# A change to a kernel

A Trainium2 kernel in Tile. Each change is traced through the code before it is run; then its result is given, and at the end why.

## The inputs

From the reference program:

~~~python
D_MODEL = 1024
BATCH = 1
SEQ = 256
DEPTH = 1
MLSTM_HEADS = 4
MLSTM_HEAD_DIM = 256
MLSTM_WIDTH = MLSTM_HEADS * MLSTM_HEAD_DIM
MLSTM_CONV = 4
MLSTM_CHUNK = 64
MOBA_HEADS = 8
MOBA_HEAD_DIM = 128
MOBA_WIDTH = MOBA_HEADS * MOBA_HEAD_DIM
MOBA_BLOCK = 256
MOBA_TOPK = 3
MOBA_Q_CHUNK = 32
NUM_BUCKETS = 32
REL_MAX_DISTANCE = 128
D_FF = 2816
FFN_CONV = 3
ALPHA = (2 * DEPTH) ** 0.25
BETA = (8 * DEPTH) ** -0.25
LN_EPS = 1e-5
SPLIT_SIZES = (MLSTM_WIDTH, MLSTM_WIDTH, MLSTM_WIDTH, MLSTM_WIDTH,
               MLSTM_HEADS, MLSTM_HEADS,
               MOBA_WIDTH, MOBA_WIDTH, MOBA_WIDTH,
               D_MODEL, D_MODEL)
N_IN = 4 * MLSTM_WIDTH + 2 * MLSTM_HEADS + 3 * MOBA_WIDTH + 2 * D_MODEL
MLSTM_V_START = 2 * MLSTM_WIDTH
MLSTM_F_START = 4 * MLSTM_WIDTH + MLSTM_HEADS
MOBA_V_START = 4 * MLSTM_WIDTH + 2 * MLSTM_HEADS + 2 * MOBA_WIDTH
kernel_name = "hybrid_mlstm_moba_convffn_deepnorm"
~~~

The reference program's inputs, by name, type and shape:

~~~text
x: float32 [1, 256, 1024]
w_in: float32 [1, 1024, 9224]
b_in: float32 [1, 9224]
conv_qk: float32 [1, 4, 2048]
mlstm_norm: float32 [1, 1024]
rel_bias: float32 [32, 8]
w_branch_a: float32 [1, 1024, 1024]
w_branch_b: float32 [1, 1024, 1024]
w_out: float32 [1, 1024, 1024]
ln1_g: float32 [1, 1024]
ln1_b: float32 [1, 1024]
w_up: float32 [1, 1024, 5632]
conv_ffn: float32 [1, 3, 5632]
w_down: float32 [1, 2816, 1024]
ln2_g: float32 [1, 1024]
ln2_b: float32 [1, 1024]
~~~

## The kernel

This version passes the check below. Parts that the changes do not touch are left out, as marked.

~~~python
import math
from contextlib import ExitStack
import numpy as np
import concourse.bass as bass
import concourse.tile as tile
from concourse import mybir
from concourse._compat import with_exitstack
F32 = mybir.dt.float32
F32R = mybir.dt.float32r
BF16 = mybir.dt.bfloat16
AF = mybir.ActivationFunctionType
ALU = mybir.AluOpType
PSUM = bass.MemoryType.PSUM
DRAM = bass.MemoryType.DRAM
P = 128
S = 256
D = 1024
KT = D // P
NG = 4
D_FF = 2816
NF = D_FF // P
NB = 32
REL_MAX = 128
ALPHA = 2.0 ** 0.25
EPS = 1e-5
ATT_SCALE = 128.0 ** -0.5
NEG = -1.0e30
LTOE = 384
WCOLS = KT * 264 + 64
V_BQM, V_BKM, V_BQB, V_BKB, V_BVB, V_BGA, V_BGB = 0, 8, 16, 24, 32, 40, 48
V_CQK, V_NORM, V_LN1G, V_LN1B, V_CFF = 56, 120, 128, 136, 144
NV = V_CFF + 3 * 2 * NF
O_QM, O_KM, O_VM, O_O, O_I, O_F = 0, 1024, 2048, 3072, 4096, 4100
O_QB, O_KB, O_VB, O_GA, O_GB = 4104, 5128, 6152, 7176, 8200
def chunk_order():
# ... lines 36 to 44 left out
    order += [("up", 20), ("up", 21), ("dn", 8), ("dn", 9), ("dn", 10)]
    assert sum(k == "up" for k, _ in order) == NF and sum(k == "dn" for k, _ in order) == NF // 2
    return order
def shift(kind, i):
    if kind in ("vm", "vb", "o"):
        return 48
    if kind in ("wa", "wb"):
        return 56
    if kind == "dn":
        return 40
    return 0 if kind == "wo" else 16
class Kernel:
    def __init__(self, ctx, tc, wst, wif, xt, x, vec, rows, bif, rel, ident, onehot, out):
        self.ctx, self.tc, self.nc = ctx, tc, tc.nc
        self.wst, self.wif_d, self.xt_d, self.x_d, self.vec_d = wst, wif, xt, x, vec
        self.rows_d, self.bif_d, self.rel_d = rows, bif, rel
        self.ident_d, self.onehot_d, self.out = ident, onehot, out
        self.order = chunk_order()
        self.raw, self.w, self.extra = {}, {}, {}
        self.evac, self.side_pe, self.side_elem, self.mixed = {}, {}, {}, {}
    def load(self, s):
        if s >= len(self.order):
            return
        t = self.stream.tile([P, 2048], F32, tag="raw", name=f"raw{s}", bufs=3)
        self.nc.sync.dma_start(t, self.wst[s])
        self.raw[s] = t
    def split_into(self, wh, wl, raw):
        self.nc.scalar.copy(wh, raw)
        self.nc.vector.tensor_sub(wl, raw, wh.bitcast(F32))
    def split(self, s):
        for f in self.split_parts(s):
            f()
    def split_parts(self, s):
        if s >= len(self.order) or s in self.w:
            return []
        raw = self.raw.pop(s)
        if s in self.extra:
            wh, wl = self.extra.pop(s)
            a = 8
        else:
            wh = self.stream.tile([P, WCOLS], F32R, tag="wh", name=f"wh{s}", bufs=3)
            wl = self.stream.tile([P, WCOLS], F32R, tag="wl", name=f"wl{s}", bufs=3)
            a = shift(*self.order[s])
        e, z, n, _ = odd(*self.order[s])
        wh, wl = (t[:, a - e:a + 2048 + z] for t in (wh, wl))
        edges = sorted({0, 256 if e else 0, 2048 if self.order[s][0] == "up" and self.order[s][1] >= 6 else 1024, 2048 - n, 2048})
        cuts = [(*(t[:, self.col(s, b):self.col(s, b) + d - b] for t in (wh, wl)), raw[:, b:d])
                for b, d in zip(edges, edges[1:])]
        self.w[s] = (wh, wl)
        return [lambda c=c: self.split_into(*c) for c in cuts]
    def col(self, s, c):
        e, z, n, _ = odd(*self.order[s])
        return c + (e if c >= 256 else 0) + (z if c >= 2048 - n else 0)
    def mm3(self, ps, ah, al, bh, bl, start, stop, first=None):
        mm = self.nc.tensor.matmul
        mm(ps, ah if first is None else first, bh, start=start, stop=False)
        mm(ps, ah, bl, start=False, stop=False)
        mm(ps, al, bh, start=False, stop=stop)
    def mm_feat(self, s, ps, xh, xl, mid=None):
        wh, wl = self.w.pop(s)
        _, _, n, first = odd(*self.order[s])
        ks = list(range(KT))
        for i, j in enumerate((1, 0) if first and n == P else (0, 1)):
            if i and mid:
                mid()
            js = ks[-1:] + ks[:-1] if first and 256 - n <= j * P else ks
            for k in js:
                a = self.col(s, k * 256 + j * P)
                self.mm3(ps[:, j, :], wh[:, a:a + P], wl[:, a:a + P], xh[:, k, :], xl[:, k, :], k == js[0],
                         k == js[-1])
    def mm_tok(self, s, ps, xh, xl, toks=(0, 1), kouter=False, ks=range(KT), first=None):
        todo = [(k, t) for k in ks for t in toks] if kouter else [(k, t) for t in toks for k in ks]
        for k, t in todo:
            c = slice(t * P, (t + 1) * P)
            a = self.col(s, k * 256)
            wh, wl = (w[:, a:a + 256] for w in self.w[s])
            self.mm3(ps[t], xh[:, k, c], xl[:, k, c], wh, wl, k == 0, k == KT - 1,
                     first if (k, t) == todo[0] else None)
    def ps_main(self, name):
        return self.psum.tile([P, 2, 256], F32, tag="mm", name=name, bufs=3)
    def ps_side(self, shape, name):
        return self.psum.tile(shape, F32, tag="sd", name=name, bufs=5)
    def run(self):
        tc, nc, ctx = self.tc, self.nc, self.ctx
        const = ctx.enter_context(tc.tile_pool(name="const", bufs=1))
        self.stream = ctx.enter_context(tc.tile_pool(name="stream", bufs=3))
        self.psum = ctx.enter_context(tc.tile_pool(name="psum", bufs=1, space=PSUM))
        dram = ctx.enter_context(tc.tile_pool(name="dram", bufs=1, space=DRAM))
        self.const = const
        ctx.enter_context(tc.manual_schedule())
        y_cm = tc.tile_pool(name="y", bufs=1, side="right")
        yp = y_cm.__enter__()
        mix_cm = tc.tile_pool(name="mix", bufs=1)
        mp = mix_cm.__enter__()
        self.yp, self.mp = yp, mp
        pre_cm = tc.tile_pool(name="pre", bufs=1)
        self.xp = xp = pre_cm.__enter__()
        warm = xp.tile([P, 512], BF16, name="warm")
        nc.vector.memset(warm, 0.0)
        wps = self.ps_side([P, 512], "warm_ps")
        for i in range(8):
            nc.tensor.matmul(wps, warm[:, :P], warm, start=True, stop=True)
        xraw = xp.tile([P, KT, S], F32, tag="xraw", name="xraw")
        xth = mp.tile([P, KT, S], F32R, name="xth")
        xtl = mp.tile([P, KT, S], F32R, name="xtl")
        self.xth, self.xtl = xth, xtl
        bo = xp.tile([P, D], F32, name="bo")
        self.bvm = mp.tile([P, D], F32, name="bvm")
        bif = xp.tile([P, 8], F32, name="bif")
        ident = const.tile([P, P], F32, name="ident")
        vec = const.tile([P, NV], F32, name="vec")
        rel = xp.tile([NB, 8], F32, name="rel")
        onehot = xp.tile([NB, LTOE], F32, name="onehot")
        self.wif = xp.tile([P, KT, 8], F32, name="wif")
        self.xfirst = mp.tile([P, P + 16], F32R, name="xfirst")[:, 16:]
        sga = yp.tile([P, KT, S], F32, name="sga")
        self.sg = {"ga": sga, "gb": yp.tile([P, KT, S], F32, name="sgb")}
        self.yah = yp.tile([P, KT, S], F32R, name="yah")
        self.yal = yp.tile([P, KT, S], F32R, name="yal")
        self.ybh = yp.tile([P, KT, S], F32R, name="ybh")
        self.ybl = yp.tile([P, KT, S], F32R, name="ybl")
        self.sigo = sigo = mp.tile([P, 2, D], F32, name="sigo")
        self.ident, self.vec = ident, vec
        raw = [self.stream.tile([P, 2048], F32, tag="raw", name=f"raw{s}", bufs=3) for s in range(2)]
        raw += [self.sg["gb"].rearrange("p k s -> p (k s)"), sigo.rearrange("p k s -> p (k s)")]
        whl = [tuple(self.stream.tile([P, WCOLS], F32R, tag=n, name=f"{n}{s}", bufs=3) for n in ("wh", "wl"))
               for s in (0, 2, 3)]
        whl.insert(1, tuple(t.rearrange("p k s -> p (k s)") for t in (self.yah, self.yal)))
        whl[2], whl[3] = (tuple(t[:, 48:48 + KT * 264] for t in whl[s]) for s in (2, 3))
        brow = sga[0:1, :, :].rearrange("p k s -> p (k s)")
        dma = nc.sync.dma_start
        cut = [(k // 4, slice(k % 4 * 512, k % 4 * 512 + 512)) for k in range(KT)]
        pieces = {0: 1, 1: 1, 2: 1, 3: 1, 4: 2, 6: 2}
        for k, (s, c) in enumerate(cut):
            dma(xraw[:, k], self.xt_d[:, k])
            for t in (2, 3, s) if k < 2 else (2, s, 3):
                if t == s:
                    dma(raw[s][:, c], self.wst[s, :, c])
                elif k in pieces:
                    d = slice(k * 256, (k + pieces[k]) * 256)
                    dma(raw[t][:, d], self.wst[t, :, d])
                if t == 3 and k == 0:
                    dma(self.wif, self.wif_d)
            if k == 3:
                dma(brow.rearrange("p (a d) -> p a d", a=2), self.rows_d[0:2, :].unsqueeze(0))
                dma(bif, self.bif_d.to_broadcast([P, 8]))
        nc.gpsimd.partition_broadcast(bo, brow[:, 0:D])
        nc.gpsimd.partition_broadcast(self.bvm, brow[:, D:2 * D])
        for t, d in ((rel, self.rel_d), (onehot, self.onehot_d), (ident, self.ident_d), (vec, self.vec_d)):
            nc.gpsimd.dma_start(t, d)
        v3 = [t.rearrange("p (k f) -> p k f", k=KT) for t in whl[3]]
        for k, (s, c) in enumerate(cut):
            self.split_into(xth[:, k], xtl[:, k], xraw[:, k])
            if k == 0:
                nc.gpsimd.tensor_copy(self.xfirst, xth[:, 0, 0:P])
            n = pieces.get(k, 0)
            d = slice(k * 256, (k + n) * 256)
            if n:
                self.split_into(whl[2][0][:, d], whl[2][1][:, d], raw[2][:, d])
            if k >= 2:
                self.split_into(whl[s][0][:, c], whl[s][1][:, c], raw[s][:, c])
            if k == 0:
                self.split_into(v3[0][:, :, 256:264], v3[1][:, :, 256:264], self.wif)
            if n:
                self.split_into(*(t[:, k:k + n, 0:256] for t in v3),
                                raw[3][:, d].rearrange("p (k f) -> p k f", k=n))
            if k < 2:
                self.split_into(whl[s][0][:, c], whl[s][1][:, c], raw[s][:, c])
        rh, rl = (xp.tile([NB, 8], F32R, name=f"rel{n}") for n in "hl")
        oneh = self.ybl.rearrange("p k s -> p (k s)")[0:NB, 0:LTOE]
        self.split_into(rh, rl, rel)
        nc.scalar.copy(oneh, onehot)
        self.step_o(whl, bo)
        for s in range(4, 9):
            if s == 7:
                self.split(4)
            self.load(s)
        g = nc.gpsimd
        self.hl = {n: (mp.tile([P, 2, S], F32R, name=n + "h"), mp.tile([P, 2, S], F32R, name=n + "l"))
                   for n in ("qm", "km", "kb")}
        self.qb = [mp.tile([P, 2, P], d, name=f"qb{n}") for n, d in (("h", F32R), ("l", F32R), ("f", F32))]
        self.kbf = mp.tile([P, 2, P], F32, name="kbf")
        self.vb = [mp.tile([P, S], d, name=f"vb{n}") for n, d in (("h", F32R), ("l", F32R), ("f", F32))]
        self.vmh = mp.tile([P, 2, 258], F32R, name="vmh")
        self.vml = mp.tile([P, 2, 258], F32R, name="vml")
        g.memset(self.vmh[:, :, 256:258].bitcast(F32), 1.0)
        g.memset(self.vml[:, :, 256:258].bitcast(F32), 0.0)
        self.cbuf = mp.tile([P, 2, S + 3], F32, name="cbuf")
        g.memset(self.cbuf[:, :, 0:3], 0.0)
        self.nM = mp.tile([P, S], F32, name="nM")
        self.nMb = mp.tile([P, S], F32, name="nMb")
        self.toe = mp.tile([P, 2, S], F32, name="toe")
        self.cv = {n: mp.tile([P, 2, S], F32, name="cv" + n) for n in ("qm", "km")}
        self.ones4 = xp.tile([4, 2 * S], F32, name="ones4")
        g.memset(self.ones4[:, 0:S], 1.0)
        g.memset(self.ones4[:, S:2 * S], 0.0)
        self.mhalf = const.tile([P, 2], F32, name="mhalf")
        g.memset(self.mhalf, -0.5)
        N = len(self.order)
        self.start_g = {}
        for s, (kind, i) in enumerate(self.order):
            if kind == "qm":
                self.start_g[i] = s
        self.pst = {}
        self.rel_bias_expand((rh, rl), oneh)
        self.gates_schedule(bif)
        for gi in range(NG):
            self.group_schedule(gi)
        self.bands = [dram.tile([2, P * LTOE], F32, name=f"band{i}") for i in range(NG)]
        self.table = dram.tile([8, LTOE], F32, name="table")
        self.mrows = dram.tile([4, S], F32, name="mrows")
        att_cm = tc.tile_pool(name="att", bufs=1)
        post_cm = tc.tile_pool(name="post", bufs=1)
        mg_cm = tc.tile_pool(name="merged", bufs=1)
        ffn_cm = tc.tile_pool(name="ffn", bufs=1)
        ahead_cm = tc.tile_pool(name="ahead", bufs=1, side="right")
# ... lines 261 to 264 left out
        for s, (kind, i) in list(enumerate(self.order))[4:]:
# ... lines 266 to 268 left out
            if s == first["wa"]:
# ... lines 270 to 274 left out
                self.mgh = mg.tile([P, KT, S], F32R, name="mgh")
                self.mgl = mg.tile([P, KT, S], F32R, name="mgl")
            if s == first["wo"]:
# ... lines 278 to 280 left out
                for j in range(2):
                    self.extra[first["up"] + j] = tuple(
                        zp.tile([P, 2112], F32R, name=f"ahead{n}{j}") for n in "hl")
            if s == first["up"]:
# ... lines 285 to 287 left out
                self.fp.tile([P, 24], F32, name="gap")
            late = s == first["up"]
            self.elem_work(s, [] if late else self.split_parts(s + 2))
            self.load(s + 5)
            if s in (first["wo"], first["wo"] + 1):
# ... lines 293 to 302 left out
    def elem_work(self, s, split=()):
        work = self.evac.pop(s - 1, [])
        work = (list(work) if isinstance(work, (list, tuple)) else [work]) + self.side_elem.pop(s, [])
        work = self.mixed.pop(s, lambda w: w)(work)
        split = list(split)
        for f in work:
            if f is not None:
                f()
            elif split:
                split.pop(0)()
        for f in split:
            f()
    def open_att(self, ap):
        self.ap = ap
        self.pt = [(ap.tile([P, 2, P], F32R, name=f"pth{i}"), ap.tile([P, 2, P], F32R, name=f"ptl{i}"),
                    ap.tile([P, P], F32, name=f"ptf{i}")) for i in range(2)]
    def copy_band(self, g):
        self.nc.gpsimd.dma_start(self.bands[g].rearrange("h (p c) -> h p c", p=P),
                                 self.table[2 * g:2 * g + 2, :].unsqueeze(1).to_broadcast([2, P, LTOE]))
    def load_band(self, g):
        src = self.bands[g][:, 127:127 + P * (LTOE - 1)].rearrange("h (p c) -> p h c", c=LTOE - 1)
        self.nc.gpsimd.dma_start(self.toe, src[:, :, 0:S])
    def step_o(self, whl, bo):
        nc = self.nc
        mm = nc.tensor.matmul
        banks = [[self.ps_side([P, 512], f"ps_o0{t}") for t in "ab"]]
        banks += [[t.rearrange("p a b -> p (a b)")[:, 0:n] for t in (self.ps_main(f"ps_o{c}a"),
# ... lines 330 to 332 left out
        def rows(k):
            a, b = (t[:, k % 4 * 512:k % 4 * 512 + 512] for t in whl[k // 4])
            for i, n in ((1, 256), (2, 264), (0, 0)) if k < 2 else ((1, 256), (0, 0), (2, 264)):
                yield (banks[i], *((t[:, k * n:k * n + n] for t in whl[i + 1]) if i else (a, b)))
        for k in range(KT):
            def go(ps, x, w, start, stop):
                for t in range(2):
                    mm(ps[t], x[:, k, t * P:(t + 1) * P], w, start=start and k == 0, stop=stop and k == KT - 1)
            for ps, wh, wl in rows(k):
                go(ps, self.xth, wh, True, False)
                go(ps, self.xtl, wh, False, False)
                go(ps, self.xth, wl, False, True)
        cols = [slice(0, 512), slice(512, 768), slice(768, D)]
        def add(i, t):
            c = cols[i]
            nc.vector.tensor_add(self.sigo[:, t, c], banks[i][t][:, 0:c.stop - c.start], bo[:, c])
        def sig(i):
            so = self.sigo[:, :, cols[i]]
            nc.scalar.activation(so, so, AF.Sigmoid)
        self.o_sums = [lambda i=i, t=t: add(i, t) for i in (2, 1) for t in range(2)]
        self.evac[3] = [lambda t=t: add(0, t) for t in range(2)] + [None, None]
        self.side_elem.setdefault(5, []).extend([lambda i=i: sig(i) for i in range(3)])
    def step_conv(self, s, n, g):
        nc = self.nc
        ps = self.ps_main(f"ps_{n}{g}")
        self.mm_feat(s, ps, self.xth, self.xtl)
        vb = (V_BQM if n == "qm" else V_BKM) + 2 * g
        ct = (0 if n == "qm" else 8) + 2 * g
        buf, cv = self.cbuf, self.cv[n]
        vec = self.vec
        def tap(t, j):
            c = V_CQK + t * 16 + ct + j
            return vec[:, c:c + 1]
        def taps():
            for j in range(2):
                nc.scalar.activation(buf[:, j, 3:], ps[:, j, :], AF.Identity, bias=vec[:, vb + j:vb + j + 1])
            for j in range(2):
                nc.vector.tensor_scalar(cv[:, j, :], buf[:, j, 3:], tap(3, j), None, op0=ALU.mult)
            for t in (2, 1, 0):
                for j in range(2):
                    nc.vector.scalar_tensor_tensor(cv[:, j, :], buf[:, j, t:t + S], tap(t, j), cv[:, j, :],
                                                   op0=ALU.mult, op1=ALU.add)
        def act():
            for m in ("qm", "km"):
                nc.scalar.activation(self.cv[m], self.cv[m], AF.Silu)
            for m in ("qm", "km"):
                self.split_into(*self.hl[m], self.cv[m])
        self.evac[s] = [taps, None, None, act] if n == "km" else [taps]
    def step_qm(self, s, g, *a):
        self.step_conv(s, "qm", g)
    def step_km(self, s, g, *a):
        self.step_conv(s, "km", g)
    def step_qb(self, s, g, *a):
        ps = self.ps_main(f"ps_qb{g}")
        self.mm_feat(s, ps, self.xth, self.xtl)
        h, l, f = self.qb
        self.evac[s] = lambda: self.split_heads(ps, V_BQB + 2 * g, slice(P, S), h, l, f)
    def step_kb(self, s, g, *a):
        ps = self.ps_main(f"ps_kb{g}")
        self.mm_feat(s, ps, self.xth, self.xtl)
        h, l = self.hl["kb"]
        self.evac[s] = lambda: self.split_heads(ps, V_BKB + 2 * g, slice(0, S), h, l, self.kbf)
    def split_heads(self, ps, voff, part, h, l, f):
        nc = self.nc
        bias = [self.vec[:, voff + j:voff + j + 1] for j in range(2)]
        for j in range(2):
            nc.scalar.activation(h[:, j, :], ps[:, j, part], AF.Identity, bias=bias[j])
        for j in range(2):
            nc.scalar.activation(f[:, j, :], ps[:, j, 0:P], AF.Identity, bias=bias[j])
        for j in range(2):
            nc.vector.scalar_tensor_tensor(l[:, j, :], ps[:, j, part], bias[j], h[:, j, :].bitcast(F32),
                                           op0=ALU.add, op1=ALU.subtract)
    def step_vm(self, s, g, *a):
        nc = self.nc
        ps = self.ps_main(f"ps_vm{g}")
        self.mm_tok(s, [ps[:, 0, :], ps[:, 1, :]], self.xth, self.xtl, first=self.xfirst)
        tmp = self.mp.tile([P, 2, 256], F32, tag="vtmp", name=f"vtmp{g}")
        def add():
            row = self.bvm[:, g * 256:(g + 1) * 256].unsqueeze(1).to_broadcast([P, 2, 256])
            nc.vector.tensor_add(tmp, ps, row)
        def cut():
            self.split_into(self.vmh[:, :, 0:256], self.vml[:, :, 0:256], tmp)
        self.evac[s] = [add, cut]
    def step_vb(self, s, g, *a):
        nc = self.nc
        ps = self.ps_main(f"ps_vb{g}")
        self.mm_tok(s, [ps[:, 0, :], ps[:, 1, :]], self.xth, self.xtl)
        h, l, f = self.vb
        def evac():
            self.split_into(h, l, ps[:, 0, :])
            nc.scalar.copy(f, ps[:, 1, :])
        self.evac[s] = evac
    def step_gate(self, s, n, g, voff):
        nc = self.nc
        ps = self.ps_main(f"ps_{n}{g}")
        self.mm_feat(s, ps, self.xth, self.xtl)
        def evac():
            for j in range(2):
                b = self.vec[:, voff + 2 * g + j:voff + 2 * g + j + 1]
                nc.scalar.activation(self.sg[n][:, 2 * g + j, :], ps[:, j, :], AF.Identity, bias=b)
        self.evac[s] = evac
    def step_ga(self, s, g, *a):
        self.step_gate(s, "ga", g, V_BGA)
    def step_gb(self, s, g, *a):
        self.step_gate(s, "gb", g, V_BGB)
    def rel_bias_expand(self, rel, onehot):
        nc = self.nc
        st = {}
        def pe():
            ps = self.ps_side([8, LTOE], "ps_rel")
            for i, r in enumerate(rel):
                nc.tensor.matmul(ps, r, onehot, start=i == 0, stop=i == 1)
            st["ps"] = ps
        def elem():
            ev = self.xp.tile([8, LTOE], F32, name="ev")
            nc.vector.tensor_scalar(ev, st["ps"], 1.0 / ATT_SCALE, None, op0=ALU.mult)
            nc.vector.memset(ev[:, 256:LTOE], NEG)
            nc.gpsimd.dma_start(self.table, ev)
            self.copy_band(0)
            self.load_band(0)
        self.side_pe.setdefault(3, []).append(pe)
        self.side_elem.setdefault(4, []).append(elem)
    def gates_schedule(self, bif):
        nc, mp = self.nc, self.xp
        st = {}
        v = nc.vector
        def e0():
            gt = mp.tile([P, 2, 8], F32, name="gt")
            for t in range(2):
                v.tensor_add(gt[:, t, :], self.psg[t][:, 256:264], bif)
            st["gt"] = gt
        def p0():
            ps = self.ps_side([4, 2, S], "ps_gt")
            for w in range(2):
                for t in range(2):
                    nc.tensor.transpose(ps[:, w, t * P:(t + 1) * P], st["gt"][:, t, 4 * w:4 * w + 4], self.ident)
            st["ps"] = ps
        def e1():
            ps = st["ps"]
            big = mp.tile([P, KT, S], F32, tag="xraw", name="gates")
            fs, t1, F, G, M, nFM, nM = (big[0:4, k, :] for k in range(7))
            v.tensor_copy(fs, ps[:, 1, :])
            v.scalar_tensor_tensor(t1, fs, -1.0, fs, op0=ALU.mult, op1=ALU.min)
            nc.scalar.activation(t1, t1, AF.Exp)
            nc.scalar.activation(t1, t1, AF.Ln, bias=1.0)
            st["g"] = fs, t1, F, G, M, nFM, nM
        def e1b():
            fs, t1, F, G, M, nFM, nM = st["g"]
            one = self.ones4[:, 0:S]
            v.scalar_tensor_tensor(fs, fs, 0.0, t1, op0=ALU.min, op1=ALU.subtract)
            v.tensor_tensor_scan(F, one, fs, 0.0, op0=ALU.mult, op1=ALU.add)
        def e1c():
            fs, t1, F, G, M, nFM, nM = st["g"]
            v.tensor_sub(G, st["ps"][:, 0, :], F)
            v.tensor_tensor_scan(M, self.ones4[:, S:2 * S], G, 0.0, op0=ALU.max, op1=ALU.max)
        def e1d():
            fs, t1, F, G, M, nFM, nM = st["g"]
            v.tensor_scalar(self.nM[0:4, :], M, -1.0, None, op0=ALU.mult)
            v.scalar_tensor_tensor(nFM, F, -1.0, M, op0=ALU.mult, op1=ALU.subtract)
            st.update(G=G, nFM=nFM)
            nc.sync.dma_start(self.mrows, self.nM[0:4, :])
        def p1():
            ps = self.ps_side([P, 2, 2, 4], "ps_gc")
            for w, n in enumerate(("G", "nFM")):
                for t in range(2):
                    nc.tensor.transpose(ps[:, w, t, :], st[n][:, t * P:(t + 1) * P], self.ident[0:4, 0:4])
            st["gc"] = ps
        def e2():
            self.gcol = self.const.tile([P, 2, 4], F32, name="gcol")
            self.floor = self.const.tile([P, 2, 4], F32, name="floor")
            nc.scalar.copy(self.gcol, st["gc"][:, 0])
            self.floor_exp = lambda: nc.scalar.activation(self.floor, st["gc"][:, 1], AF.Exp)
        b = self.start_g[0]
        self.gate_sums = e0
        self.side_pe.setdefault(b, []).append(p0)
        self.mixed[b + 1] = lambda w: w[0:1] + [None, None] + w[1:] + [e1]
        self.mixed[b + 2] = lambda w: w + [e1b, None, e1c, None, e1d]
        self.side_pe.setdefault(b + 5, []).append(p1)
        self.gate_cols = e2
    def group_schedule(self, g):
        nc = self.nc
        v, a = nc.vector, nc.scalar
        st = {}
        b = self.start_g[g]
        def row_m():
            nc.sync.dma_start(self.nMb, self.mrows[g:g + 1, :].to_broadcast([P, S]))
        def pe_s():
            qh, ql = self.hl["qm"]
            kh, kl = self.hl["km"]
            pss = self.ps_side([P, 2, S], f"pss{g}")
            for k in range(2):
                self.mm3(pss[:, 1, :], kh[:, k, 0:P], kl[:, k, 0:P], qh[:, k, :], ql[:, k, :], k == 0, k == 1)
            for k in range(2):
                nc.tensor.matmul(pss[:, 0, P:], self.cv["km"][:, k, P:], self.cv["qm"][:, k, P:],
                                 start=k == 0, stop=k == 1)
            st["pss"] = pss
        def el_w():
            if g == 0:
                self.gate_cols()
            wt = self.ap.tile([P, 3, P], F32, tag="wt", name=f"wt{g}")
            psw = self.nMb
            a.activation(wt[:, 0, :], psw[:, P:], AF.Exp, bias=self.gcol[:, 1, g:g + 1])
            a.activation(wt[:, 1:3, :], psw, AF.Exp, bias=self.gcol[:, 0, g:g + 1])
            nc.gpsimd.affine_select(wt[:, 0:2, :], wt[:, 0:2, :], pattern=[[0, 2], [1, P]], base=0,
                                    channel_multiplier=-1, compare_op=ALU.is_ge, fill=0.0)
            st["wt"] = wt
        def el_s():
            sp = st["wt"]
            src = st["pss"].rearrange("p t c -> p (t c)")[:, P:]
            v.scalar_tensor_tensor(sp.rearrange("p t c -> p (t c)"), src, 1.0 / 16.0,
                                   sp.rearrange("p t c -> p (t c)"), op0=ALU.mult, op1=ALU.mult)
            sph = self.ap.tile([P, 3, P], F32R, tag="sph", name=f"sph{g}")
            spl = self.ap.tile([P, 3, P], F32R, tag="spl", name=f"spl{g}")
            a.copy(sph, sp)
            st["sp"] = (sph, spl)
            st["spf"] = sp
        def el_s2():
            sph, spl = st["sp"]
            v.tensor_sub(spl, st["spf"], sph.bitcast(F32))
        def pe_n():
            sph, spl = st["sp"]
            n0 = self.ps_side([P, 258], f"psn0_{g}")
            n1 = self.ps_side([P, 258], f"psn1_{g}")
            vh, vl = self.vmh, self.vml
            self.mm3(n0, sph[:, 1, :], spl[:, 1, :], vh[:, 0, :], vl[:, 0, :], True, True)
            self.mm3(n1, sph[:, 2, :], spl[:, 2, :], vh[:, 0, :], vl[:, 0, :], True, False)
            self.mm3(n1, sph[:, 0, :], spl[:, 0, :], vh[:, 1, :], vl[:, 1, :], False, True)
            st["n"] = (n0, n1)
        def el_n1():
            mv = self.ap.tile([P, 2, 2], F32, tag="mv", name=f"mv{g}")
            den = self.ap.tile([P, 2], F32, tag="den", name=f"den{g}")
            scl = self.ap.tile([P, 2], F32, tag="scl", name=f"scl{g}")
            yt = self.ap.tile([P, 2, S], F32, tag="yt", name=f"yt{g}")
            bs = self.ap.tile([P, 2, 6], F32, tag="bs", name=f"bs{g}")
            n = st["n"]
            T = range(2)
# ... lines 569 to 579 left out
        def el_n1b():
            mv, den, scl, yt = st["nn"]
            n = st["n"]
            for t in range(2):
                v.scalar_tensor_tensor(yt[:, t, :], n[t][:, 0:S], mv[:, t, 0:1],
                                       self.sigo[:, t, g * S:(g + 1) * S], op0=ALU.subtract, op1=ALU.mult)
                if t == 0:
                    v.tensor_mul(scl, mv[:, :, 1], den)
            v.tensor_mul(scl, scl, den)
            v.tensor_scalar(scl, scl, EPS, None, op0=ALU.add)
            nc.gpsimd.tensor_tensor(scl, scl, self.mhalf, op=ALU.pow)
            st["yt"], st["scl"], st["den"] = yt, scl, den
        def el_n2():
            yt, scl = st["yt"], st["scl"]
            v.tensor_mul(scl, scl, st["den"])
            for t in range(2):
                a.activation(yt[:, t, :], yt[:, t, :], AF.Copy, scale=scl[:, t:t + 1])
        def pe_y():
            psy = self.ps_side([P, 2, S], f"psy{g}")
            for j in range(2):
                for t in range(2):
                    nc.tensor.transpose(psy[:, j, t * P:(t + 1) * P], st["yt"][:, t, j * P:(j + 1) * P], self.ident)
            st["psy"] = psy
        def el_y():
            for j in range(2):
                c = 2 * g + j
                gain = self.vec[:, V_NORM + c:V_NORM + c + 1]
                a.activation(self.yah[:, c, :], st["psy"][:, j, :], AF.Copy, scale=gain)
                v.scalar_tensor_tensor(self.yal[:, c, :], st["psy"][:, j, :], gain, self.yah[:, c, :].bitcast(F32),
                                       op0=ALU.mult, op1=ALU.subtract)
        def pe_l(i):
            qh, ql, qf = self.qb
            kh, kl = self.hl["kb"]
            ps = self.ps_side([P, 2, S], f"psl{g}_{i}")
            self.mm3(ps[:, 1, :], qh[:, i, :], ql[:, i, :], kh[:, i, :], kl[:, i, :], True, True)
            nc.tensor.matmul(ps[:, 0, 0:P], qf[:, i, :], self.kbf[:, i, :], start=True, stop=True)
            st["l", i] = ps
        def el_l(i):
            h = 2 * g + i
            ps = st["l", i]
            lg = self.ap.tile([P, 3, P], F32, tag="lg", name=f"lg{h}", bufs=2)
            mx = self.ap.tile([P, 2], F32, tag="mx", name=f"mx{h}", bufs=2)
            sm = self.ap.tile([P, 2], F32, tag="sm", name=f"sm{h}", bufs=2)
            seg = ((lg[:, 0, :], ps[:, 0, 0:P], self.toe[:, i, P:2 * P]),
                   (lg[:, 1:3, :].rearrange("p t c -> p (t c)"), ps[:, 1, :], self.toe[:, i, :]))
            for t, (o, p, tb) in enumerate(seg):
                v.tensor_tensor_reduce(out=o, in0=p, in1=tb, scale=ATT_SCALE, scalar=-3.0e38, op0=ALU.add, op1=ALU.max,
                                       accum_out=mx[:, t:t + 1])
# ... lines 628 to 630 left out
        def el_e(i):
            seg, mx, sm = st["m", i]
            for t, (o, p, tb) in enumerate(seg):
                a.activation(o, o, AF.Exp, bias=mx[:, t:t + 1], accum_out=sm[:, t:t + 1])
        def el_l2(i):
            seg, mx, sm = st["m", i]
            v.reciprocal(sm, sm)
            for t, (o, p, tb) in enumerate(seg):
                v.tensor_scalar(o, o, sm[:, t:t + 1], None, op0=ALU.mult)
        def pe_t(i):
            ps = self.ps_side([P, 3, P], f"pst{g}_{i}")
            for k in range(3):
                nc.tensor.transpose(ps[:, k, :], st["p", i][:, k, :], self.ident)
            st["t", i] = ps
        def el_t(i):
            th, tl, tf = self.pt[i]
            ps = st["t", i]
            self.split_into(th, tl, ps[:, 0:2, :])
            a.copy(tf, ps[:, 2, :])
        def pe_o():
            ps = self.ps_side([P, 2, S], f"pso{g}")
            vh, vl, vf = self.vb
            for i in range(2):
                th, tl, tf = self.pt[i]
                c = slice(i * P, (i + 1) * P)
                mm = nc.tensor.matmul
                mm(ps[:, i, :], vh[:, c], th, start=True, stop=False)
                mm(ps[:, i, P:], vf[:, c], tf, start=False, stop=False)
                mm(ps[:, i, :], vh[:, c], tl, start=False, stop=False)
                mm(ps[:, i, :], vl[:, c], th, start=False, stop=True)
            st["o"] = ps
        def el_o():
            ps = st["o"]
            for i in range(2):
                h = 2 * g + i
                bias = self.vec[:, V_BVB + h:V_BVB + h + 1]
                a.activation(self.ybh[:, h, :], ps[:, i, :], AF.Identity, bias=bias)
                v.scalar_tensor_tensor(self.ybl[:, h, :], ps[:, i, :], bias, self.ybh[:, h, :].bitcast(F32),
                                       op0=ALU.add, op1=ALU.subtract)
        def at(where, k, f):
            where.setdefault(b + k, []).append(f)
        if g:
            at(self.side_elem, 1, lambda: self.load_band(g))
        if g < NG - 1:
            at(self.side_elem, 6, lambda: self.copy_band(g + 1))
        o = int(g < NG - 1)
        at(self.side_elem, 3 + o, row_m)
        at(self.side_pe, 4 + o, pe_s)
        at(self.side_pe, 4 + o, lambda: pe_l(0))
        at(self.side_pe, 5 + o, lambda: pe_l(1))
        at(self.side_pe, 5 + o, pe_n)
        if o:
            self.mixed[b + 6] = lambda w: [el_w, lambda: el_l(0), w[0], lambda: el_e(0), el_s, lambda: el_l2(0),
                                           el_s2] + w[1:]
        else:
            self.mixed[b + 5] = lambda w: [w[0], el_w, lambda: el_l(0), w[1], lambda: el_e(0), el_s,
                                           lambda: el_l2(0), el_s2] + w[2:]
        if g == 0:
            at(self.side_elem, 6, lambda: self.floor_exp())
        at(self.side_pe, 6 + o, lambda: pe_t(0))
        at(self.side_pe, 6 + o, lambda: pe_t(1))
        self.mixed[b + 6 + o] = lambda w: [lambda: el_l(1), lambda: el_e(1), el_n1] + w + [lambda: el_l2(1), el_n1b]
        at(self.side_pe, 7 + o, pe_y)
        at(self.side_pe, 7 + o, pe_o)
        self.mixed[b + 7 + o] = lambda w: [lambda: el_t(0), el_n2, lambda: el_t(1)] + w
        at(self.side_elem, 8 + o, el_y)
        at(self.side_elem, 8 + o, el_o)
    def open_post(self, pp):
        nc = self.nc
        self.pp = pp
        self.xtok = pp.tile([P, 2, D], F32, name="xtok")
        nc.gpsimd.dma_start(self.xtok, self.x_d.rearrange("(t p) d -> p t d", p=P))
        self.load_ln_rows(0)
        self.x1 = pp.tile([P, 2, D], F32, name="x1")
        self.x1h = pp.tile([P, KT, S], F32R, name="x1h")
        self.x1l = pp.tile([P, KT, S], F32R, name="x1l")
    def load_ln_rows(self, i):
        self.lnrow = []
        for j in range(2):
            t = self.pp.tile([P, D], F32, tag=f"lnrow{j}", name=f"lnrow{i}{j}")
            self.nc.gpsimd.dma_start(t, self.rows_d[2 + 2 * i + j:3 + 2 * i + j, :].to_broadcast([P, D]))
            self.lnrow.append(t)
    def step_wa(self, s, c, *a):
        nc = self.nc
        ps = self.ps_main(f"ps_wa{c}")
        self.mm_feat(s, ps, self.yah, self.yal)
        def evac():
            ga = self.sg["ga"][:, 2 * c:2 * c + 2, :]
            nc.scalar.activation(ga, ga, AF.Sigmoid)
            nc.vector.tensor_mul(ga, ps, ga)
        self.evac[s] = evac
    def step_wb(self, s, c, *a):
# ... lines 723 to 725 left out
        def evac():
            ga = self.sg["ga"][:, 2 * c:2 * c + 2, :]
            gb = self.sg["gb"][:, 2 * c:2 * c + 2, :]
            h, l = self.mgh[:, 2 * c:2 * c + 2, :], self.mgl[:, 2 * c:2 * c + 2, :]
            nc.scalar.activation(gb, gb, AF.Sigmoid)
            nc.vector.tensor_mul(gb, ps, gb)
            nc.vector.tensor_add(gb, gb, ga)
            nc.scalar.copy(h, gb)
            nc.vector.tensor_sub(l, gb, h.bitcast(F32))
        self.evac[s] = evac
    def step_wo(self, s, c, *a):
        nc, v = self.nc, self.nc.vector
        if c == 0:
            self.st = [self.ln_tiles(f"1_{t}") for t in range(2)]
# ... lines 740 to 744 left out
        w0 = s - c
        def mm(t, cc, ks=range(KT)):
            self.mm_tok(w0 + cc, [self.dst[0][cc], self.dst[1][cc]], self.mgh, self.mgl, toks=(t,), ks=ks)
        def pre(t, cols, bank):
            self.ln_part(self.st[t], self.xtok[:, t, :], self.acc[t][bank], cols)
        if c == 0:
            self.mm_tok(s, [self.dst[0][0], self.dst[1][0]], self.mgh, self.mgl, kouter=True)
        elif c == 1:
            for cc in (1, 2, 3):
                mm(0, cc)
                if cc == 2:
                    pre(0, (0, 512), 0)
            def evac():
                pre(0, (512, 1024), 1)
                self.ln_scale(self.st[0])
                self.x1_tok(0)
            self.evac[s] = evac
        elif c == 2:
            mm(1, 1)
            self.w.pop(w0 + 1)
            mm(1, 2)
            self.w.pop(w0 + 2)
            self.side_pe.setdefault(s, []).append(lambda: self.x1_transpose(0, 0))
            self.evac[s] = [lambda: self.x1_split(0, 0)]
        else:
            pre(1, (0, 512), 0)
            pre(1, (512, 768), 1)
# ... lines 772 to 776 left out
            def evac():
                pre(1, (768, 1024), 2)
                self.ln_scale(self.st[1])
                self.x1_tok(1)
            self.evac[s] = evac
    def ln_tiles(self, name):
        pp = self.pp
        return {"r": pp.tile([P, D], F32, tag="lnr", name="r" + name, bufs=2),
                "bs": pp.tile([P, 3, 6], F32, tag="lnbs", name="bs" + name, bufs=2),
                "mv": pp.tile([P, 2], F32, tag="lnmv", name="mv" + name, bufs=2),
                "rs": pp.tile([P, 1], F32, tag="lnrs", name="rs" + name, bufs=2), "n": 0}
    def ln_part(self, st, res, acc, cols):
        v = self.nc.vector
        c = slice(*cols)
        v.scalar_tensor_tensor(st["r"][:, c], res[:, c], ALPHA, acc, op0=ALU.mult, op1=ALU.add)
        v.bn_stats(st["bs"][:, st["n"], :], st["r"][:, c])
        st["n"] += 1
    def ln_scale(self, st):
        nc, v = self.nc, self.nc.vector
        v.bn_aggr(st["mv"], st["bs"][:, 0:st["n"], :].rearrange("p a b -> p (a b)"))
        v.tensor_scalar(st["rs"], st["mv"][:, 1:2], EPS, None, op0=ALU.add)
        nc.gpsimd.tensor_tensor(st["rs"], st["rs"], self.mhalf[:, 0:1], op=ALU.pow)
    def ln_apply(self, out, st, cols):
        self.ln_center(st, cols)
        self.ln_gain(out, st, cols)
    def ln_center(self, st, cols):
        v = self.nc.vector
        for c in cols:
            v.scalar_tensor_tensor(st["r"][:, c], st["r"][:, c], st["mv"][:, 0:1], self.lnrow[0][:, c],
                                   op0=ALU.subtract, op1=ALU.mult)
    def ln_gain(self, out, st, cols):
        v = self.nc.vector
        for c in cols:
            v.scalar_tensor_tensor(out[:, c], st["r"][:, c], st["rs"], self.lnrow[1][:, c],
                                   op0=ALU.mult, op1=ALU.add)
    def x1_tok(self, t):
        for h in range(2):
            self.ln_apply(self.x1[:, t, :], self.st[t], [slice(h * 512 + q * 256, h * 512 + q * 256 + 256)
                                                         for q in range(2)])
    def x1_transpose(self, t, h):
        ps = self.ps_main(f"ps_t{t}{h}").rearrange("p a b -> p (a b)")
        for k in range(4):
            kk = 4 * h + k
            self.nc.tensor.transpose(ps[:, k * P:(k + 1) * P], self.x1[:, t, kk * P:(kk + 1) * P], self.ident)
        self.pst[t, h] = ps
    def x1_split(self, t, h):
        k = slice(4 * h, 4 * h + 4)
        tk = slice(t * P, (t + 1) * P)
        self.split_into(self.x1h[:, k, tk], self.x1l[:, k, tk],
                        self.pst.pop((t, h)).rearrange("p (a b) -> p a b", a=4))
    def step_up(self, s, i, *a):
# ... lines 828 to 830 left out
        if i < 2:
            for k in range(KT):
                if i == 0 and k == KT - 1:
                    self.x1_transpose(1, 0)
                for j in range(2):
                    self.mm_tok(s - i + j, [self.pt_up[j][:, t, :] for t in range(2)], self.x1h, self.x1l,
                                toks=(i,), ks=(k,))
            if i == 0:
                def trans():
                    self.x1_transpose(1, 1)
                    for h in range(2):
                        self.x1_split(1, h)
# ... lines 843 to 845 left out
            tu = self.fp.tile([P, 2, 2, S], F32, name="tu")
            def copy():
                for j in range(2):
                    self.nc.scalar.copy(tu[:, j], self.pt_up[j])
            def back():
                for j in range(2):
                    ps = self.ps_side([P, 2, S], f"ps_upT{j}")
                    for f in range(2):
                        for t in range(2):
                            self.nc.tensor.transpose(ps[:, f, t * P:(t + 1) * P], tu[:, j, t, f * P:(f + 1) * P],
                                                     self.ident)
                    self.pt_up[j] = ps
            self.evac[s] = copy
            self.back = back
            self.up_parts = [self.up_evac(j, lambda j=j: self.pt_up[j]) for j in range(2)]
            return
        ps = self.ps_main(f"ps_up{i}")
        self.mm_feat(s, ps, self.x1h, self.x1l, self.back if i == 2 else None)
        conv, gate = self.up_evac(i, lambda: ps)
        parts = [conv, None, None, gate]
        if i == 2:
# ... lines 867 to 869 left out
    def up_evac(self, i, get_ps):
        v, act, pp = self.nc.vector, self.nc.scalar, self.fp
        st = {}
        def tap(t, j):
            c = V_CFF + t * 2 * NF + j * NF + i
            return self.vec[:, c:c + 1]
        def conv():
            ps = get_ps()
            cu = st["cu"] = pp.tile([P, 2, S], F32, tag="cu", name=f"cu{i}", bufs=3)
            for j in range(2):
                act.activation(cu[:, j, :], ps[:, j, :], AF.Copy, scale=tap(2, j))
            for t in (1, 0):
                o = 2 - t
                for j in range(2):
                    v.scalar_tensor_tensor(cu[:, j, o:], ps[:, j, :S - o], tap(t, j), cu[:, j, o:],
                                           op0=ALU.mult, op1=ALU.add)
        def gate():
            cu = st["cu"]
            hh = pp.tile([P, S], F32R, tag="hh", name=f"hh{i}", bufs=6)
            hl = pp.tile([P, S], F32R, tag="hlo", name=f"hl{i}", bufs=6)
            act.activation(cu[:, 0, :], cu[:, 0, :], AF.Silu)
            v.tensor_mul(cu[:, 0, :], cu[:, 0, :], cu[:, 1, :])
            self.split_into(hh, hl, cu[:, 0, :])
            self.hid[i] = (hh, hl)
            if i == 5:
                self.load_ln_rows(1)
        return [conv, gate]
    def step_dn(self, s, d, *a):
# ... lines 898 to 903 left out
        def mm(dd, kk, t, ps, cols, fresh=0):
            w = [x.rearrange("p (k f) -> p k f", k=2)[:, kk, slice(*cols)] for x in self.w[s - d + dd]]
            k = 2 * dd + kk
            hh, hl = (x[:, t * P:(t + 1) * P] for x in self.hid[k])
            self.mm3(ps, hh, hl, w[0], w[1], k == fresh, k == NF - 1)
        def part(t, q):
            ps, cols = self.acc[t][q]
            self.ln_part(self.st[t], self.x1[:, t, :], ps, cols)
        d0 = NF // 2 - 3
        if d < d0:
# ... lines 914 to 918 left out
            return
        ks = [(d0 + i, kk) for i in range(3) for kk in range(2)]
        (p0, c0), (p1, c1) = self.acc[1]
        if d == d0:
            for k in ks:
                for q in self.acc[0]:
                    mm(*k, 0, *q)
            self.evac[s] = [lambda: part(0, 0), lambda: part(0, 1), lambda: self.ln_scale(self.st[0]),
                            lambda: self.ln2_out(0)]
        else:
            if d == d0 + 1:
                for k in ks:
                    mm(*k, 1, p0, c0)
                self.evac[s] = [lambda: part(1, 0)]
            else:
                for k in ks:
                    mm(*k, 1, p1[:, 0:256], (512, 768))
                for k in ks:
                    mm(*k, 1, self.quarter, (768, D), 2 * d0)
    def ln2_out(self, t):
        nc, st = self.nc, self.st[t]
        r, mv, rs = st["r"], st["mv"], st["rs"]
        def store(a, b):
            nc.sync.dma_start(self.out[0, t * P:(t + 1) * P, a:b], r[:, a:b])
        if t == 0:
            for h in range(2):
                self.ln_apply(r, st, [slice(h * 512 + q, h * 512 + q + 256) for q in (0, 256)])
                store(h * 512, h * 512 + 512)
            return
        self.ln_center(st, [slice(0, 256), slice(256, 512), slice(512, D)])
        for c in (slice(0, 384), slice(384, 768), slice(768, D)):
            self.ln_gain(r, st, [c])
            store(c.start, c.stop)
    def finish(self):
        ps = self.acc[1][1][0]
        st, x = self.st[1], self.x1[:, 1, :]
        self.ln_part(st, x, ps[:, 0:256], (512, 768))
        c = slice(768, D)
        v = self.nc.vector
        v.scalar_tensor_tensor(st["r"][:, c], x[:, c], ALPHA, ps[:, 256:512], op0=ALU.mult, op1=ALU.add)
        v.tensor_add(st["r"][:, c], st["r"][:, c], self.quarter)
        v.bn_stats(st["bs"][:, st["n"], :], st["r"][:, c])
        st["n"] += 1
        self.ln_scale(self.st[1])
        self.ln2_out(1)
@with_exitstack
def tile_hybrid_layer(ctx, tc, *args):
    Kernel(ctx, tc, *args).run()
def odd(kind, i):
    if kind == "kb":
        return 0, 8, 128, False
    if kind == "ga" and i < NG - 1:
        return 0, 8, 128, True
    if (kind, i) == ("up", 2):
        return 0, 8, 256, True
    if (kind, i) in (("vb", 3), ("up", 0), ("up", 1)):
        return 8, 0, 0, False
    return 0, 0, 0, False
_INS = ["wst", "wif", "xt", "x", "vec", "rows", "bif", "rel", "ident", "onehot"]
def _buckets(n):
    half = NB // 2
    nf = np.maximum(n, half).astype(np.float32)
    large = half + (np.log(nf / np.float32(half)) / math.log(REL_MAX / half) * (NB - half)).astype(np.int32)
    return np.where(n < half, n, np.minimum(large, NB - 1))
def _layout(w_in, b_in, conv_qk, mlstm_norm, rel_bias, w_branch_a, w_branch_b, w_out, ln1_g, ln1_b, w_up, conv_ffn,
            w_down, ln2_g, ln2_b, x):
    def cols(w, off, n=256):
        return w[:, off:off + n].reshape(KT, P, n).transpose(1, 0, 2).reshape(P, KT * n)
# ... lines 987 to 989 left out
    wst = np.empty((len(order), P, 2048), np.float32)
# ... lines 991 to 998 left out
        elif kind in flat:
# ... lines 1000 to 1002 left out
    def col(a):
        return a.reshape(-1, P).T
# ... lines 1005 to 1022 left out
def kernel(**inputs):
# ... lines 1024 to 1030 left out
    for name in _INS:
        a = np.ascontiguousarray(lay[name])
        arrays[f"in_{name}_dram"] = a
        args.append(nc.dram_tensor(f"in_{name}_dram", a.shape, mybir.dt.from_np(a.dtype), kind="ExternalInput").ap())
    args.append(nc.dram_tensor("out_0_dram", (1, S, D), F32, kind="ExternalOutput").ap())
# ... lines 1036 to 1040 left out
~~~

## The check

Each version is built for the chip and then run in the instruction-level simulator with its race detector on. The run must end, and the outputs must be finite and agree with the reference within bounds. A version can fail by a data race, a semaphore race, a deadlock, NaN or inf, wrong values, a read of memory that it has not written, or a refusal by the build. The simulator fills memory that was never written with NaN and refuses most reads of bytes that still belong to an earlier tile. Tile gives a tile its slot at its first write; tiles of one tag take their slots in the order in which the code first writes them, while other ready work may be reordered; a deadlock over slots is found when the kernel is built. The race detector takes semaphore waits and drains, with what follows from them, as order. Queue order serves between TensorE's matmuls and transposes, except in the row-tile case below; on another engine it does not order a compute instruction's write after an earlier compute instruction's read, whatever the distance. It also counts as data races, when nothing orders them, two engines on one PSUM bank and 32-partition quadrant, reads included; two matmuls from different row tiles of one tiling mode into one bank and quadrant; and two Pool instructions in which different Q7 cores both read or both write the same 16 partitions, the cores being counted from each operand's start partition. A wait on an engine's compute instruction covers its earlier compute instructions. Most reads of SBUF or PSUM bytes last written under another tensor's name are refused, padding included.

## Change 1, to the kernel above

~~~diff
--- before.py
+++ after.py
@@ -139,11 +139,10 @@
         self.yp, self.mp = yp, mp
         pre_cm = tc.tile_pool(name="pre", bufs=1)
         self.xp = xp = pre_cm.__enter__()
-        warm = xp.tile([P, 512], BF16, name="warm")
-        nc.vector.memset(warm, 0.0)
         wps = self.ps_side([P, 512], "warm_ps")
+        one = nc.const_aps.tensor(1.0, [P, 512], BF16)
         for i in range(8):
-            nc.tensor.matmul(wps, warm[:, :P], warm, start=True, stop=True)
+            nc.tensor.matmul(wps, one[:, :P], one, start=True, stop=True)
         xraw = xp.tile([P, KT, S], F32, tag="xraw", name="xraw")
         xth = mp.tile([P, KT, S], F32R, name="xth")
         xtl = mp.tile([P, KT, S], F32R, name="xtl")
@@ -173,19 +172,19 @@
         whl[2], whl[3] = (tuple(t[:, 48:48 + KT * 264] for t in whl[s]) for s in (2, 3))
         brow = sga[0:1, :, :].rearrange("p k s -> p (k s)")
         dma = nc.sync.dma_start
+        nc.gpsimd.dma_start(self.wif, self.wif_d)
         cut = [(k // 4, slice(k % 4 * 512, k % 4 * 512 + 512)) for k in range(KT)]
-        pieces = {0: 1, 1: 1, 2: 1, 3: 1, 4: 2, 6: 2}
-        for k, (s, c) in enumerate(cut):
-            dma(xraw[:, k], self.xt_d[:, k])
-            for t in (2, 3, s) if k < 2 else (2, s, 3):
-                if t == s:
+        for k in range(0, KT, 2):
+            d = slice(k * 256, k * 256 + 512)
+            dma(xraw[:, k:k + 2], self.xt_d[:, k:k + 2])
+            dma(raw[2][:, d], self.wst[2, :, d])
+            for t in (3, k, k + 1) if k == 0 else (k, 3, k + 1):
+                if t == 3:
+                    dma(raw[3][:, d], self.wst[3, :, d])
+                else:
+                    s, c = cut[t]
                     dma(raw[s][:, c], self.wst[s, :, c])
-                elif k in pieces:
-                    d = slice(k * 256, (k + pieces[k]) * 256)
-                    dma(raw[t][:, d], self.wst[t, :, d])
-                if t == 3 and k == 0:
-                    dma(self.wif, self.wif_d)
-            if k == 3:
+            if k == 2:
                 dma(brow.rearrange("p (a d) -> p a d", a=2), self.rows_d[0:2, :].unsqueeze(0))
                 dma(bif, self.bif_d.to_broadcast([P, 8]))
         nc.gpsimd.partition_broadcast(bo, brow[:, 0:D])
@@ -193,23 +192,25 @@
         for t, d in ((rel, self.rel_d), (onehot, self.onehot_d), (ident, self.ident_d), (vec, self.vec_d)):
             nc.gpsimd.dma_start(t, d)
         v3 = [t.rearrange("p (k f) -> p k f", k=KT) for t in whl[3]]
-        for k, (s, c) in enumerate(cut):
-            self.split_into(xth[:, k], xtl[:, k], xraw[:, k])
+        r3 = raw[3].rearrange("p (k f) -> p k f", k=KT)
+        for k, n in ((0, 1), (1, 1), (2, 2), (4, 2), (6, 2)):
+            ks = slice(k, k + n)
+            d = slice(k * 256, (k + n) * 256)
+            two = (*(t[:, d] for t in whl[2]), raw[2][:, d])
+            if k == 0:
+                nc.vector.tensor_copy(two[0], two[2])
+            self.split_into(xth[:, ks], xtl[:, ks], xraw[:, ks])
             if k == 0:
                 nc.gpsimd.tensor_copy(self.xfirst, xth[:, 0, 0:P])
-            n = pieces.get(k, 0)
-            d = slice(k * 256, (k + n) * 256)
-            if n:
-                self.split_into(whl[2][0][:, d], whl[2][1][:, d], raw[2][:, d])
-            if k >= 2:
-                self.split_into(whl[s][0][:, c], whl[s][1][:, c], raw[s][:, c])
-            if k == 0:
+                nc.vector.tensor_sub(two[1], two[2], two[0].bitcast(F32))
                 self.split_into(v3[0][:, :, 256:264], v3[1][:, :, 256:264], self.wif)
-            if n:
-                self.split_into(*(t[:, k:k + n, 0:256] for t in v3),
-                                raw[3][:, d].rearrange("p (k f) -> p k f", k=n))
-            if k < 2:
-                self.split_into(whl[s][0][:, c], whl[s][1][:, c], raw[s][:, c])
+            else:
+                self.split_into(*two)
+            three = [lambda: self.split_into(*(t[:, ks, 0:256] for t in v3), r3[:, ks])]
+            one = [lambda s=s, c=c: self.split_into(whl[s][0][:, c], whl[s][1][:, c], raw[s][:, c])
+                   for s, c in cut[ks]]
+            for f in three + one if k < 2 else one[:1] + three + one[1:]:
+                f()
         rh, rl = (xp.tile([NB, 8], F32R, name=f"rel{n}") for n in "hl")
         oneh = self.ybl.rearrange("p k s -> p (k s)")[0:NB, 0:LTOE]
         self.split_into(rh, rl, rel)
~~~

### Trace

**Step 1. The hunks.**
- Hunk 1 drops the tile `warm` (pool `pre`, [128,512] BF16, 1 KiB per partition) and its memset. It adds `one = nc.const_aps.tensor(1.0, [P, 512], BF16)` as both operands of eight warm-up matmuls into `wps` (tag `sd`, one bank).
- Hunk 2 moves the load of `self.wif` to the gpsimd queue, ahead of `cut`. The load loop now steps by pairs, k = 0, 2, 4, 6. It writes `xraw[:, k:k + 2]`, `raw[2][:, d]`, `raw[3][:, d]` and `raw[s][:, c]`. The rows and `bif` are loaded at k == 2.
- Hunk 3 regroups the splits as (0,1), (1,1), (2,2), (4,2), (6,2). It adds `r3`, `two`, `three` and `one`, and a vector copy in place of the scalar copy for the first piece of stream 2.

**Step 2. Warm-up operands.** Is `one` legal for TensorE, and are its bytes written first? Shape: stationary [128,128], moving [128,512], output [128,512] F32, which is 2 KiB and exactly one bank. Values: every product is 1, so each output is 128, finite, and each matmul has `start=True`. `wps` is not read in the printed lines. If the AP is a broadcast, its step 0 lies within the stated range for fast weight load. Who writes the bf16 constant is not printed. The Trainium skill does not say, so this stays a small residual doubt. The name `one` is rebound later in hunk 3, after the eight matmuls were traced, so nothing picks up the wrong object.

**Step 3. The removed memset.** No wait in the printed code belongs to `warm` alone, since Tile derives them all. Pool `pre` shrinks by 1 KiB, so space does not get worse.

**Step 4. `wif` on gpsimd.** The destination [128,8,8] F32 equals the source dtype and needs no cast. The reader is `self.split_into(v3[0][:, :, 256:264], v3[1][:, :, 256:264], self.wif)`, traced later, so Tile records the write-to-read dependency.

**Step 5. The load loop, first trip.** For k = 0, d = 0:512. `xraw[:, 0:2]` and `raw[2][:, 0:512]` are loaded. The tuple is `(3, k, k + 1) if k == 0`, giving t = 3, 0, 1.
- t = 3: `raw[3][:, 0:512]`.
- t = 0: cut[0] = (0, 0:512), so `raw[0][:, 0:512]`.
- t = 1: cut[1] = (0, 512:1024), so `raw[0][:, 512:1024]`.

That trip loads everything it should.

**Step 6. The second trip.** For k = 2, d = 512:1024. `xraw[:, 2:4]` and `raw[2][:, 512:1024]` are loaded. The tuple is `(k, 3, k + 1)`, giving (2, 3, 3). Here 3 is both the marker for stream 3 and the value of k + 1. Does the code tell them apart?
- t = 2: cut[2] = (0, 1024:1536), so `raw[0][:, 1024:1536]`.
- t = 3: `if t == 3:` takes `dma(raw[3][:, d], self.wst[3, :, d])`.
- t = 3 again, meant as k + 1: the same test is true again, so `raw[3][:, 512:1024]` is loaded a second time.

The `else` branch with cut[3] = (0, 1536:2048) is not entered. The repeated load writes the same data to the same bytes; Tile's write-after-write tracking orders it, and it harms nothing by itself.

**Step 7. Remaining trips.** For k = 4 the tuple is (4, 3, 5): cut[4] = (1, 0:512), stream 3 at 1024:1536, cut[5] = (1, 512:1024). For k = 6 it is (6, 3, 7): cut[6] = (1, 1024:1536), stream 3 at 1536:2048, cut[7] = (1, 1536:2048). Stream 1 is whole, streams 2 and 3 are whole, and `xraw` is whole. Stream 0 holds only columns 0:1536.

**Step 8. Can anything else fill `raw[0][:, 1536:2048]`?** `raw[0]` is the tile `raw0` of tag `raw`, created by the list comprehension for s in range(2). Its only writes in this version are the three cut pieces. `self.load(s)` starts at s = 4 and allocates new tiles. The first trip writes a different column range, so no line closes the gap.

**Step 9. Is the gap read?** Splits at (k, n) = (2, 2): ks = 2:4, `cut[ks]` = (0, 1024:1536) and (0, 1536:2048). The list `one` has two lambdas with s and c bound as defaults. The order is `one[:1] + three + one[1:]`, so `one[1]` runs `split_into(whl[0][0][:, 1536:2048], whl[0][1][:, 1536:2048], raw[0][:, 1536:2048])`. `nc.scalar.copy(wh, raw)` reads 512 unwritten fp32 columns on all 128 partitions, and `tensor_sub` reads them again.

Are they fresh memory or an old tile's? `raw0` is the first tile with tag `raw`, and no earlier tile writes that slot in the printed code. The bytes were never written, and the simulator has NaN there. The halves would then enter `step_o` at k = 3, whose `rows` slices `k % 4 * 512` = 1536 of whl[0], and on to `sigo`.

**Step 10. The rest of hunk 3.** `two` at k = 0 is 0:256. `tensor_copy(two[0], two[2])` writes F32R from F32 on VectorE, and the subtraction follows with the F32 view; Tile adds the same-engine wait. At k = 2, d is 512:1024, and `r3[:, 2:4]` is [128,2,256], matching `v3[:, 2:4, 0:256]`. The pieces cover 0:2048 in all. `three` and `one` run inside their trip, so late binding of ks does not matter. `xfirst` still reads `xth[:, 0, 0:P]` after the split of block 0.

**Step 11. `brow` and `bif`.** They are issued once, at k == 2, before both `partition_broadcast` calls in program order. This closes at once.

**Step 12. Weighing.** One fault is certain on every schedule: cut[3] is not loaded because `t == 3` swallows k + 1 at k = 2, and the split of stream 0, columns 1536:2048, reads unwritten memory. Nothing before it is a clear fault; the bf16 constant is only a doubt. The same defect would show as NaN downstream if the read itself were let through, but the read of unwritten bytes comes first. The forecast is a failure by a read of memory that was never written.

Verdict before the run: it reads memory that it has not written, or goes out of bounds (chance of passing: 2 in 100).

### Result

The version read memory that it had not written, or went out of bounds.

~~~text
RuntimeError: Attempt to read data for sbuf tensor raw0_105 (id: 25) accessed memory that's uninitialized
~~~

## Trying a fix

Step 6 found this fault: at k = 2 the marker 3 swallows k + 1, so cut[3] is never loaded. The message's tensor `raw0_105` is `raw[0]`, whose unwritten columns 1536:2048 the split in step 9 reads. The marker must differ from every index.

~~~diff
--- before.py
+++ after.py
@@ -179,6 +179,6 @@
             dma(xraw[:, k:k + 2], self.xt_d[:, k:k + 2])
             dma(raw[2][:, d], self.wst[2, :, d])
-            for t in (3, k, k + 1) if k == 0 else (k, 3, k + 1):
-                if t == 3:
+            for t in (None, k, k + 1) if k == 0 else (k, None, k + 1):
+                if t is None:
                     dma(raw[3][:, d], self.wst[3, :, d])
                 else:
~~~

With None as the marker, the trip at k = 2 loads cut[3], columns 1536:2048 of `raw[0]`, and loads stream 3 once. Each of the eight cuts is then loaded once, and the DMA count stays the same. No tile or wait is added by hand. What remains is a fault the first one hid, perhaps in the bf16 constant or the regrouped splits; neither shows one in the printed lines, so a pass is expected. Chance of passing: 91 in 100.

The patched version passed the check.

The run confirms that a marker no index can equal closes the gap. It does not isolate the other hunks, such as the regrouped splits or the bf16 constant operands, and the patched version was not run on a chip. The patch cures the fault: the missing load is issued in place of a repeated one. It adds no order by hand and gives up no part of the change. The printed lines show no second place to mend.

## Why change 1 failed

The deciding rule, no read of unwritten bytes, comes from the message and the check; the missing write comes from the code. In the earlier kernel `if t == s:` was tested first, with s being 0 or 1, so the markers 2 and 3 could not collide. A chip (not run) would be harmed: stale SBUF contents would enter the weights that `step_o` multiplies at k = 3.

The trace in hindsight. Step 6 decided it by running the second trip with real numbers, and steps 8 and 9 followed the gap to its reader; all three hold. The doubt in step 2 about who writes the bf16 constant is settled for the simulator: the patched version keeps those operands and passes. That says nothing about the chip. The values carried on into `sigo` rest partly on left-out lines of `step_o`, though its printed `rows` and `go` show the read.

To carry over. When a loop is rewritten so that one variable holds both a marker number and computed indices, list its values for every trip and check that no index equals the marker, then check that the loads cover every column the later splits read.
